# A change to a kernel

A Trainium2 kernel in raw Bass. Each change is traced through the code before it is run; then its result is given, and at the end why.

## The inputs

From the reference program:

~~~python
D_MODEL = 1024
BATCH = 1
SEQ = 1024
DEPTH = 2
DEC_BATCH = 8
DEC_SEQ = 16
PAST_LEN = 512
CHUNK = 64
N_ATTN_LAYERS = (DEPTH + 1) // 2
N_SSM_LAYERS = DEPTH // 2
EPS = 1e-6
F32 = jnp.float32
A_HEADS = 8
A_KV_HEADS = 2
A_GROUP = A_HEADS // A_KV_HEADS
HEAD_DIM = 64
A_WIDTH = A_HEADS * HEAD_DIM
KV_WIDTH = A_KV_HEADS * HEAD_DIM
WINDOW = 128
BAND_CHUNKS = WINDOW // CHUNK
ROPE_DIM = HEAD_DIM // 4
ROPE_THETA = 500000.0
ATTN_SCALE = HEAD_DIM ** -0.5
WIN_CACHE = min(WINDOW, PAST_LEN)
WIN_PROMPT = min(WINDOW, SEQ)
B_WIDTH = D_MODEL // 2
B_CONV = 3
AB_IN = A_WIDTH + 2 * KV_WIDTH + 3 * B_WIDTH
AB_OUT_IN = A_WIDTH + B_WIDTH
SSM_INNER = 2 * D_MODEL
SSM_HEADDIM = 64
SSM_HEADS = SSM_INNER // SSM_HEADDIM
SSM_GROUPS = 4
SSM_HPG = SSM_HEADS // SSM_GROUPS
SSM_STATE = 128
SSM_CONV = 4
SSM_GN = SSM_GROUPS * SSM_STATE
SSM_CONV_CH = SSM_INNER + 2 * SSM_GN
SSM_IN = 2 * SSM_INNER + 2 * SSM_GN + SSM_HEADS
D_FF = -(-8 * D_MODEL // (3 * 256)) * 256
def setup_inputs(seed: int = 0) -> dict:
    key = jax.random.key(seed)
    ks = jax.random.split(key, 26)
    NA, NS = N_ATTN_LAYERS, N_SSM_LAYERS
    def nrm(k, shape, scale):
        return jax.random.normal(k, shape, F32) * scale
    dt0 = jnp.exp(jax.random.uniform(ks[20], (NS, SSM_HEADS), F32, math.log(1e-3), math.log(1e-1)))
    return {
        'x_prompt': nrm(ks[0], (BATCH, SEQ, D_MODEL), 1.0),
        'x_sample': nrm(ks[1], (DEC_BATCH, DEC_SEQ, D_MODEL), 1.0),
        'cache_attn_k': nrm(ks[2], (NA, DEC_BATCH, WIN_CACHE, A_KV_HEADS, HEAD_DIM), 1.0),
        'cache_attn_v': nrm(ks[3], (NA, DEC_BATCH, WIN_CACHE, A_KV_HEADS, HEAD_DIM), 1.0),
        'state_sconv': nrm(ks[4], (NA, DEC_BATCH, B_CONV - 1, B_WIDTH), 1.0),
        'state_ssm_conv': nrm(ks[5], (NS, DEC_BATCH, SSM_CONV - 1, SSM_CONV_CH), 1.0),
        'state_ssm': nrm(ks[6], (NS, DEC_BATCH, SSM_HEADS, SSM_HEADDIM, SSM_STATE), 0.1),
        'norm_g': 1.0 + nrm(ks[7], (DEPTH, 4, D_MODEL), 0.05),
        'ab_w_in': nrm(ks[8], (NA, D_MODEL, AB_IN), D_MODEL ** -0.5),
        'ab_w_out': nrm(ks[9], (NA, AB_OUT_IN, D_MODEL), AB_OUT_IN ** -0.5),
        'attn_sinks': nrm(ks[10], (NA, A_HEADS), 0.5),
        'sconv_w': nrm(ks[11], (NA, B_CONV, B_WIDTH), B_CONV ** -0.5),
        'ssm_w_in': nrm(ks[12], (NS, D_MODEL, SSM_IN), D_MODEL ** -0.5),
        'ssm_conv_w': nrm(ks[13], (NS, SSM_CONV, SSM_CONV_CH), SSM_CONV ** -0.5),
        'ssm_conv_b': nrm(ks[14], (NS, SSM_CONV_CH), 0.02),
        'ssm_dt_bias': dt0 + jnp.log(-jnp.expm1(-dt0)),
        'ssm_a_log': jnp.log(jax.random.uniform(ks[15], (NS, SSM_HEADS), F32, 1.0, 16.0)),
        'ssm_d': 1.0 + nrm(ks[16], (NS, SSM_HEADS), 0.1),
        'ssm_norm_g': 1.0 + nrm(ks[17], (NS, SSM_INNER), 0.05),
        'ssm_w_out': nrm(ks[18], (NS, SSM_INNER, D_MODEL), SSM_INNER ** -0.5),
        'ffn_w_gate': nrm(ks[19], (DEPTH, D_MODEL, D_FF), D_MODEL ** -0.5),
        'ffn_w_up': nrm(ks[21], (DEPTH, D_MODEL, D_FF), D_MODEL ** -0.5),
        'ffn_w_down': nrm(ks[22], (DEPTH, D_FF, D_MODEL), D_FF ** -0.5),
    }
def setup_inputs(seed=0):
    import zlib
    import numpy as np
    out = dict(_drawn_inputs(seed))
    spreads = {}
    factors = {'attn_sinks': 8.0}
    for name, (base, spread) in spreads.items():
        noise = np.random.default_rng([zlib.crc32(name.encode()), seed]).standard_normal(out[name].shape)
        drawn = base * np.exp(spread * noise) if base else spread * noise
        out[name] = __import__('jax').numpy.asarray(drawn.astype(out[name].dtype))
    for name, factor in factors.items():
        out[name] = (out[name] * factor).astype(out[name].dtype)
    return out
~~~

## The kernel

This version passes the check below. Parts that the changes do not touch are left out, as marked.

~~~python
from contextlib import ExitStack
import numpy as np
import concourse.bass as bass
from concourse import mybir
F32, F16 = mybir.dt.float32, mybir.dt.float16
AF = mybir.ActivationFunctionType
ALU = mybir.AluOpType
AX_X = mybir.AxisListType.X
ds = bass.ds
P = 128
D, SEQ, STREAMS, STEP = 1024, 1024, 8, 16
T = SEQ + STREAMS * STEP
TT = T // P
BLOCKS, BW = 3, T // 3
BT = TT // BLOCKS
KD = D // P
HEADS, GROUP, HD, CHUNK = 8, 4, 64, 64
# ... lines 18 to 22 left out
SG, SHPG, SHD, SN = 4, 8, 64, 128
SHEADS = SG * SHPG
GW = SHPG * SHD
UNIT = KD * P
WSCALE = 64.0
EPS = 1e-6
MODEL_SCALE = 1.0 / D
# ... lines 30 to 35 left out
        self.nc, self.ctx = nc, ctx
# ... lines 37 to 52 left out
    def sbuf(self, name, shape, dtype, ctx=None):
        return (ctx or self.ctx).enter_context(self.nc.sbuf_tensor(name, shape, dtype))
    def psum(self, name, shape, ctx):
        return ctx.enter_context(self.nc.psum_tensor(name, shape, F32))
    def sem(self, name):
        self.stage_sems.append(self.nc.alloc_semaphore(name))
        return self.stage_sems[-1]
# ... lines 60 to 66 left out
    def load_weights(self, sp, u, i=0):
        if u >= self.starts[-1]:
            return
        (w, cols), start = self.segment_of(u)
        if u >= 2:
            sp.wait_ge(self.w_hi_ready, u - 1 + 2 * i)
            sp.wait_ge(self.w_lo_ready, u - 1 + 2 * i)
        src = w[ds(u - start + 2 * i, 1), :, :].rearrange("a p c -> (a p) c") if not isinstance(i, int) \
            else w[u - start + 2 * i, :, :]
        sp.dma_start(self.w_raw[:, u % 2, 0:cols], src).then_inc(self.w_loaded[u % 2], 16)
    def split_hi(self, act, u, i=0, acc=None, acc_value=None):
        if u >= self.starts[-1]:
            return
        cols = self.segment_of(u)[0][1]
        act.wait_ge(self.w_loaded[u % 2], 16 * (u // 2 + 1) + 16 * i)
        if acc is not None:
            act.wait_ge(acc, acc_value)
        self.nc.scalar.activation(self.w_hi[:, u % 2, 0:cols], self.w_raw[:, u % 2, 0:cols], AF.Copy,
                                  scale=WSCALE).then_inc(self.w_hi_ready, 1)
    def split_lo(self, dve, u, i=0, acc=None, acc_value=None):
        if u >= self.starts[-1]:
            return
        cols = self.segment_of(u)[0][1]
        if acc is not None:
            dve.wait_ge(acc, acc_value)
        dve.wait_ge(self.w_hi_ready, u + 1 + 2 * i)
        self.nc.vector.scalar_tensor_tensor(self.w_lo[:, u % 2, 0:cols], self.w_raw[:, u % 2, 0:cols], WSCALE,
                                            self.w_hi[:, u % 2, 0:cols], ALU.mult, ALU.subtract
                                            ).then_inc(self.w_lo_ready, 1)
# ... lines 96 to 98 left out
    def multiply(self, out, u, k_tiles, x_hi, x_lo, k0, cols, first, last, tile_ready=None):
        for k in range(k_tiles):
            if tile_ready is not None:
                tile_ready(k)
            wh = self.w_hi[:, u % 2, k * P:(k + 1) * P]
            wl = self.w_lo[:, u % 2, k * P:(k + 1) * P]
            xh, xl = x_hi[:, k0 + k, cols], x_lo[:, k0 + k, cols]
            self.nc.tensor.matmul(out, wh, xh, start=(first and k == 0), stop=False)
            self.nc.tensor.matmul(out, wh, xl, start=False, stop=False)
            mm = self.nc.tensor.matmul(out, wl, xh, start=False, stop=(last and k == k_tiles - 1))
        return mm
def blk(b):
    return slice(b * BW, (b + 1) * BW)
# ... lines 112 to 129 left out
def split_u(c, eng, split, s, u, i, last, acc, per=BLOCKS):
# ... lines 131 to 139 left out
        self.sum_ready, self.root_ready, self.inv_ready, self.spread_ready = (
            c.sem(f"{tag}_{x}") for x in ("sum_ready", "root_ready", "inv_ready", "spread_ready"))
        self.root = c.sbuf(tag + "_root", [P, len(blocks), BT], F32, ctx)
        self.inv = c.sbuf(tag + "_inv", [P, len(blocks), BT], F32, ctx)
    def sums(self, pe, b):
        for k, t in enumerate(tiles_of(b)):
            mm = pe.matmul(self.banks[b][:, BW + k:BW + k + 1], self.c.acc[:, t * P:(t + 1) * P],
                           self.c.ones[:, 0:1], start=True, stop=True)
        mm.then_inc(self.sum_ready, 1)
# ... lines 149 to 166 left out
    def __init__(self, c, ctx, tag, post, pre, x_in, x_out, banks, bufs, pool_lo=5, early=False, tail=False,
                 squares=True):
        self.c, self.post, self.pre, self.x_in, self.x_out, self.pool_lo = c, post, pre, x_in, x_out, pool_lo
# ... lines 170 to 172 left out
        self.squares = [] if not squares else SQ_EARLY if tail else [] if not pre else blocks[len(SQ_EARLY):] if early else blocks
        self.pool_x = not pre
        self.xr, self.sq, self.h = bufs
        self.slots = self.xr.shape[1] if post else 0
        self.ring = self.sq.shape[1]
        self.x_loaded = [[c.sem(f"{tag}_x_loaded{b}{k}") for k in range(2)] for b in range(BLOCKS)]
# ... lines 179 to 195 left out
    def load_x(self, sp, n):
        b, half = self.res[n], KD // 2
        for k in range(2):
            if n >= self.slots:
                self.x_done(sp, KD * (n - self.slots) + half * (k + 1))
            rows = slice(k * half, (k + 1) * half)
            sp.dma_start(self.xr[:, n % self.slots, rows], self.x_in[:, rows, blk(b)]).then_inc(self.x_loaded[b][k], 16)
# ... lines 203 to 209 left out
    def sync(self, sp, between=None):
# ... lines 211 to 258 left out
    def sums(self, pe, b):
        if b in self.squares:
            pe.wait_ge(self.sum_done, (KD - 1) * (self.squares.index(b) + 1))
        self.rms_x.sums(pe, b)
# ... lines 263 to 269 left out
    def in_turn(self, begin, root, finish, between=None):
# ... lines 271 to 313 left out
        def root(b):
            self.rms_x.inverses(dve, b)
# ... lines 316 to 355 left out
        def root(b):
            self.rms_x.roots(act, b)
# ... lines 358 to 384 left out
    def gpsimd(self, pool):
        g, c = self.c.nc.gpsimd, self.c
        def finish(b):
            for j in range(self.pool_lo):
                pool.wait_ge(self.hi_ready, KD * b + j + 1)
                g.tensor_tensor(c.x_lo[:, j, blk(b)], self.h[:, j], c.x_hi[:, j, blk(b)], ALU.subtract
                                ).then_inc(self.lo_pool, 1)
        if self.pre:
            self.in_turn(lambda b, tiles: self.add_squares(pool, b, tiles), lambda b: None, finish)
            return
        for b in self.res:
            self.add_x_pool(pool, b)
class Start:
    def __init__(self, c, ctx, tag, post, pre, x_in, x_out, y_banks, x_banks, bufs, early, pool_tiles, out=None):
# ... lines 399 to 402 left out
        self.squares = list(range(BLOCKS))
        self.xr, self.sq = bufs
        self.slots = self.xr.shape[1]
        self.x_loaded = [[c.sem(f"{tag}_x_loaded{b}{k}") for k in range(2)] for b in range(BLOCKS)]
        self.rms_y = Rms(c, ctx, tag + "_post", y_banks, self.res)
        self.scaled, self.x_ready, self.x_pool = (
            c.sem(f"{tag}_{x}") for x in ("scaled", "x_ready", "x_pool"))
        self.sq_ready, self.pair_ready, self.pair_used, self.root_ready = (
            c.sem(f"{tag}_{x}") for x in ("sq", "pair", "pair_used", "root"))
        self.hi_ready, self.lo_ready, self.factor_ready = (c.sem(f"{tag}_{x}") for x in ("hi", "lo", "factor"))
# ... lines 413 to 441 left out
    def sums(self, pe, b, i):
        n = self.squares.index(b)
        pe.wait_ge(self.pair_ready, KD // 2 * n + i + 1)
        if b == 2 and i == 0:
            pe.wait_ge(self.factor_ready, 1)
        pe.matmul(self.x_banks[b][:, 0:BW], self.c.ones, self.sq[:, KD * b + 2 * i], start=(i == 0), stop=(i == KD // 2 - 1)
                  ).then_inc(self.pair_used, 1)
# ... lines 449 to 494 left out
    def factor(self, dve, b):
        c, acc = self.c, self.c.acc[:, blk(b)]
        dve.wait_ge(self.root_ready, b + 1)
        c.nc.vector.reciprocal(acc, acc).then_inc(self.factor_ready, 1)
# ... lines 499 to 528 left out
    def square(self, act, b, j):
        self.c.nc.scalar.activation(self.sq[:, KD * b + j], self.c.y[:, j, blk(b)], AF.Square).then_inc(self.sq_ready, 1)
    def root(self, act, b):
        c = self.c
        act.wait_ge(self.pair_used, KD // 2 * (self.squares.index(b) + 1))
        c.nc.scalar.activation(c.acc[:, blk(b)], self.x_banks[b][:, 0:BW], AF.Sqrt, bias=c.eps[:, 1:2],
                               scale=MODEL_SCALE * WSCALE * WSCALE).then_inc(self.root_ready, 1)
# ... lines 536 to 563 left out
        pair = self.sq[:, KD * b + 2 * i]
        self.c.nc.gpsimd.tensor_tensor(pair, pair, self.sq[:, KD * b + 2 * i + 1], ALU.add).then_inc(self.pair_ready, 1)
    def gpsimd(self, pool):
        c = self.c
        for b in self.squares:
            for j in range(KD + 4):
                if b in self.res and j in self.pool_tiles:
                    n = self.res.index(b)
                    y = c.y[:, j, blk(b)]
                    pool.wait_ge(self.x_loaded[b][2 * j // KD], 16)
                    pool.wait_ge(self.scaled, KD * n + j + 1)
                    c.nc.gpsimd.tensor_tensor(y, y, self.xr[:, n % self.slots, j], ALU.add).then_inc(self.x_pool, 1)
                if j % 2 and j >= 3 and j // 2 - 1 < KD // 2:
                    self.add_pair(pool, b, j // 2 - 1)
class Ahead:
    def __init__(self, c, ctx, tag, post, pre, x_in, x_out, y_banks, x_banks, xr, slots, h, made, pool_lo, pool_tiles=()):
        self.c, self.post, self.pre, self.x_in, self.x_out = c, post, pre, x_in, x_out
        self.x_banks, self.xr, self.slots, self.h = x_banks, xr, slots, h
        self.pool_lo, self.pool_tiles = pool_lo, pool_tiles
        self.res = [BLOCKS - 1] if post else []
        self.squares = [b for b in range(BLOCKS) if b not in made]
        self.x_loaded = [[c.sem(f"{tag}_x_loaded{b}{k}") for k in range(2)] for b in range(BLOCKS)]
        if post:
            self.rms_y = Rms(c, ctx, tag + "_post", y_banks, self.res)
            self.scaled, self.x_ready, self.x_pool = (c.sem(f"{tag}_{x}") for x in ("scaled", "x_ready", "x_pool"))
        self.sq_ready, self.pair_ready, self.pair_used, self.root_ready, self.factor_ready = (
            c.sem(f"{tag}_{x}") for x in ("sq", "pair", "pair_used", "root", "factor"))
        self.h_ready, self.hi_ready, self.lo_pool, self.lo_dve = (
            c.sem(f"{tag}_{x}") for x in ("h", "hi", "lo_pool", "lo_dve"))
# ... lines 593 to 601 left out
    def load_x(self, sp, b, into):
        half = KD // 2
        for k in range(2):
            rows = slice(k * half, (k + 1) * half)
            sp.dma_start(into[:, rows], self.x_in[:, rows, blk(b)]).then_inc(self.x_loaded[b][k], 16)
# ... lines 607 to 617 left out
    def sums(self, pe, b):
        n = self.squares.index(b)
        for i in range(KD // 2):
            pe.wait_ge(self.pair_ready, KD // 2 * n + i + 1)
            pe.matmul(self.x_banks[b][:, 0:BW], self.c.ones, self.slot(b, 2 * i), start=(i == 0),
                      stop=(i == KD // 2 - 1)).then_inc(self.pair_used, 1)
# ... lines 624 to 644 left out
    def square(self, act, b, tiles):
        n = self.squares.index(b)
        for j in tiles:
            self.x_done(act, b, j + 1)
            if n >= 2:
                act.wait_ge(self.pair_used, KD // 2 * (n - 2) + j // 2 + 1)
            self.c.nc.scalar.activation(self.slot(b, j), self.c.y[:, j, blk(b)], AF.Square).then_inc(self.sq_ready, 1)
    def root(self, act, b):
        c = self.c
        act.wait_ge(self.pair_used, KD // 2 * (self.squares.index(b) + 1))
        c.nc.scalar.activation(c.acc[:, blk(b)], self.x_banks[b][:, 0:BW], AF.Sqrt, bias=c.eps[:, 0:1],
                               scale=MODEL_SCALE).then_inc(self.root_ready, 1)
    def high(self, act, b):
        for j in range(KD):
            act.wait_ge(self.h_ready, KD * b + j + 1)
            self.c.nc.scalar.copy(self.c.x_hi[:, j, blk(b)], self.h[:, j]).then_inc(self.hi_ready, 1)
# ... lines 661 to 697 left out
    def factor(self, dve, b):
        acc, n = self.c.acc[:, blk(b)], self.squares.index(b)
        dve.wait_ge(self.root_ready, n + 1)
        self.c.nc.vector.reciprocal(acc, acc).then_inc(self.factor_ready, 1)
        dve.wait_ge(self.factor_ready, n + 1)
# ... lines 703 to 712 left out
    def low(self, dve, b):
        c = self.c
        for j in range(self.pool_lo, KD):
            dve.wait_ge(self.hi_ready, KD * b + j + 1)
            c.nc.vector.tensor_tensor(c.x_lo[:, j, blk(b)], self.h[:, j], c.x_hi[:, j, blk(b)], ALU.subtract
                                      ).then_inc(self.lo_dve, 1)
# ... lines 719 to 735 left out
    def add_pairs(self, pool, b, pairs):
        n = self.squares.index(b)
        for i in pairs:
            pool.wait_ge(self.sq_ready, KD * n + 2 * i + 2)
            pair = self.slot(b, 2 * i)
            self.c.nc.gpsimd.tensor_tensor(pair, pair, self.slot(b, 2 * i + 1), ALU.add).then_inc(self.pair_ready, 1)
    def low_pool(self, pool, b):
        c = self.c
        for j in range(self.pool_lo):
            pool.wait_ge(self.hi_ready, KD * b + j + 1)
            c.nc.gpsimd.tensor_tensor(c.x_lo[:, j, blk(b)], self.h[:, j], c.x_hi[:, j, blk(b)], ALU.subtract
                                      ).then_inc(self.lo_pool, 1)
    def gpsimd(self, pool):
# ... lines 749 to 757 left out
        for j in self.pool_tiles:
            b = self.res[0]
            y = c.y[:, j, blk(b)]
            pool.wait_ge(self.x_loaded[b][2 * j // KD], 16)
            pool.wait_ge(self.scaled, j + 1)
            c.nc.gpsimd.tensor_tensor(y, y, self.xr[:, j], ALU.add).then_inc(self.x_pool, 1)
# ... lines 764 to 767 left out
def lead_buffers(c, ctx, tag, slots=2, ring=4, h=True):
    xr = c.sbuf(tag + "_xr", [P, slots, KD, BW], F32, ctx) if slots else None
    return xr, c.sbuf(tag + "_sq", [P, ring, BW], F32, ctx), c.sbuf(tag + "_h", [P, KD, BW], F32, ctx) if h else None
def stage_qkv(c, block, a, s):
    nc, n, rot = c.nc, 6, 5
    with ExitStack() as ctx:
        tables = c.sbuf("rope_tables", [P, 2, T], F32, ctx)
        raw = c.sbuf("qkv_raw", [P, 3, BW], F32, ctx)
# ... lines 776 to 783 stand in the diff
                                                     ("qkv_acc", "qkv_raw_ready", "qkv_swapped", "v_ready"))
        cos_done, sin_done, rope_done = c.sem("rope_cos"), c.sem("rope_sin"), c.sem("rope_done")
        def q_parts(j, b):
            lo, hi = b * BW // CHUNK, min((b + 1) * BW, SEQ) // CHUNK
            parts = [(c.q_prompt[:, lo:hi, j, :], 0, (hi - lo) * CHUNK)]
            if b == BLOCKS - 1:
                parts.append((c.q_stream[:, :, j, :], (hi - lo) * CHUNK, BW))
# ... lines 791 to 807 stand in the diff
            sp.dma_start(a["kv_prompt"][0], c.k[:, SEQ - P:SEQ]).then_inc(c.kv_stored, 16)
            sp.dma_start(a["kv_prompt"][1], c.v[:, SEQ - P:SEQ]).then_inc(c.kv_stored, 16)
            sp.dma_start(a["kv_sample"][0], c.k[:, SEQ:T]).then_inc(c.kv_stored, 16)
            sp.dma_start(a["kv_sample"][1], c.v[:, SEQ:T]).then_inc(c.kv_stored, 16)
        @block.tensor
        def _(pe):
            def swap(m):
                pe.wait_ge(raw_ready, m + 1)
                if m >= 3:
# ... lines 817 to 829 stand in the diff
                c.weights_split(pe, s + j)
# ... lines 831 to 888 stand in the diff
    def streams(shift, n=STEP):
        rest = view[:, SEQ + hist:SEQ + hist + STREAMS * (STEP + hist)]
        return rest.rearrange("p (s t) -> p s t", s=STREAMS)[:, :, shift:shift + n]
# ... lines 892 to 898 stand in the diff
    products = [(j, kind, b) for j in range(n) for kind in range(kinds) for b in range(BLOCKS)]
    steps = [("prompt", n) for n in range(SEQ // CHUNK)] + [("stream", n) for n in range(STREAMS)]
    with ExitStack() as ctx:
        cache = c.sbuf("kv_cache", [P, 2, STREAMS, P], F32, ctx)
# ... lines 903 to 908 left out
        ps_s = [c.psum(f"scores{g}", [P, 512], ctx) for g in range(2)]
        ps_p = [c.psum(f"prob_t{n}", [P, 512], ctx) for n in range(2)]
        ps_v = c.psum("vals_t", [P, 512], ctx)
        ps_o = c.psum("attn_out", [P, 512], ctx)
        cache_loaded, sinks_loaded, neg_ready = c.sem("cache_loaded"), c.sem("sinks_loaded"), c.sem("neg_sinks_ready")
        s_ready, max_ready, cap_ready, negm_ready, sinkm_ready, exp_ready, sinke_ready = (
            c.sem("at_" + x) for x in ("scores", "max", "scaled", "negm", "sinkm", "exp", "sinke"))
        den_ready, inv_ready, prob_ready, pt_ready, pta_copied, ptb_copied = (
            c.sem("at_" + x) for x in ("den", "inv", "prob", "pt", "pta_copied", "ptb_copied"))
        v_ready, v_copied, o_ready, out_ready, hi_ready, lo_ready = (
            c.sem("at_" + x) for x in ("vt", "v_copied", "o", "out", "hi", "lo"))
        out = c.sbuf("attn_out_sb", [P, 2, 256], F32, ctx)
        conv = c.sbuf("conv", [P, 2, T], F32, ctx)
        gate = c.sbuf("gate_c", [P, T], F32, ctx)
        u = c.sbuf("conv_in", [P, n, XW], F32, ctx)
        taps = c.sbuf("sconv_taps", [P, 3, n], F32, ctx)
        gated = c.sbuf("gated", [P, 3, BW], F32, ctx)
        bank = [c.psum(f"cv{b}", [P, 512], ctx) for b in range(2)]
        hist_loaded, zeroed, taps_loaded = c.sem("shist_loaded"), c.sem("shist_zeroed"), c.sem("staps_loaded")
# ... lines 928 to 933 stand in the diff
        def split_behind(eng, split, m):
            if m % BLOCKS == BLOCKS - 1:
                split(eng, s + m // BLOCKS + 2, 0, acc_ready, m + 1)
        def shape(step):
            kind, n = step
            if kind == "stream":
# ... lines 940 to 942 left out
        def token(step):
            kind, n = step
            return SEQ + STEP * n if kind == "stream" else CHUNK * n
# ... lines 946 to 968 left out
        def _(pe):
# ... lines 970 to 1032 left out
            def project(ms):
                for m in ms:
                    c.weights_split(pe, s + m // BLOCKS)
                    if m >= 2:
                        j, kind, b = products[m - 2]
# ... lines 1038 to 1055 left out
        def _(dve):
# ... lines 1057 to 1059 left out
            def front(i):
                step = steps[i]
                nq, units, rows, na, nb = shape(step)
                kind = 1 if step[0] == "stream" else 0
                nu, p = 2 * units, i % 2
                dve.wait_ge(s_ready, i + 1)
                for g in range(2):
                    src = ps_s[g][0:rows, 0:192 * units].rearrange("p (w k) -> p w k", w=units)[:, :, 0:na + nb]
                    ins = nc.vector.reduce_max(small[0:rows, p, 0, g * units:(g + 1) * units], src, AX_X)
# ... lines 1069 to 1073 left out
                nc.vector.tensor_tensor(small[0:rows, p, 2, 0:nu], small[0:rows, p, 1, 0:nu],
                                        neg_sinks[0:rows, kind, 0:nu], ALU.min).then_inc(negm_ready, 1)
                dve.wait_ge(negm_ready, i + 1)
                nc.vector.tensor_tensor(small[0:rows, p, 3, 0:nu], small[0:rows, p, 2, 0:nu],
                                        sinks[0:rows, kind, 0:nu], ALU.add).then_inc(sinkm_ready, 1)
                dve.wait_ge(v_ready, i + 1)
                if i >= 2:
                    dve.wait_ge(o_ready, i - 1)
                if step[0] == "prompt":
                    ins = nc.vector.tensor_copy(vals[0:na, p, 0, :], ps_v[0:na, 0:P])
                if nb:
                    ins = nc.vector.tensor_copy(vals[0:nb, p, 1, :], ps_v[0:nb, P:2 * P])
                ins.then_inc(v_copied, 1)
            def probabilities(i):
# ... lines 1088 to 1091 left out
                nc.vector.tensor_tensor(small[0:rows, p, 5, 0:nu], small[0:rows, p, 4, 0:nu], small[0:rows, p, 3, 0:nu],
                                        ALU.add).then_inc(den_ready, 1)
                dve.wait_ge(den_ready, i + 1)
                nc.vector.reciprocal(small[0:rows, p, 5, 0:nu], small[0:rows, p, 5, 0:nu]).then_inc(inv_ready, 1)
# ... lines 1096 to 1109 left out
            def copy_out(i):
                nq = shape(steps[i])[0]
                dve.wait_ge(o_ready, i + 1)
                if i >= 2:
                    dve.wait_ge(lo_ready, i - 1)
                nc.vector.tensor_copy(out[:, i % 2, 0:4 * nq], ps_o[:, 0:4 * nq]).then_inc(out_ready, 1)
            def convolve(j):
# ... lines 1117 to 1121 left out
                for tap in range(3):
                    if tap:
                        dve.wait_ge(tap_done, 6 * j + 2 * tap)
                    for dst, seq in zip(outs, (prompt, streams)):
                        if tap == 0:
                            ins = nc.vector.tensor_scalar(dst, seq(0), taps[:, 0, j:j + 1], None, ALU.mult)
                        else:
                            ins = nc.vector.scalar_tensor_tensor(dst, seq(tap), taps[:, tap, j:j + 1], dst,
                                                                 ALU.mult, ALU.add)
                        ins.then_inc(tap_done, 1)
            def products_read(ms):
                for m in ms:
                    j, kind, b = products[m]
                    src = bank[m % 2]
                    lo, hi = b * BW, min((b + 1) * BW, SEQ)
# ... lines 1137 to 1143 stand in the diff
                            nc.vector.scalar_tensor_tensor(
                                sequences(u[:, j, :], 2)[1](2),
                                src[:, SEQ - 2 * BW:BW].rearrange("p (s t) -> p s t", s=STREAMS), 1 / WSCALE,
# ... lines 1147 to 1153 stand in the diff
                        nc.vector.scalar_tensor_tensor(gated[:, b, :], src[:, 0:BW], 1 / WSCALE,
                                                       conv[:, j % 2, blk(b)], ALU.mult, ALU.mult
                                                       ).then_inc(gated_ready, 1)
                    split_behind(dve, c.split_lo, m)
            nc.vector.memset(u[:, :, 0:2], 0.0).then_inc(zeroed, 1)
# ... lines 1159 to 1173 left out
        def _(act):
            def front(i):
# ... lines 1176 to 1181 left out
                for n in range(nu):
                    w = n % units
                    ins = nc.scalar.activation(prob[0:rows, p, n, 0:na + nb],
# ... lines 1185 to 1187 left out
                ins.then_inc(exp_ready, 1)
# ... lines 1189 to 1198 left out
            def split_out(i):
                nq, t0, p = shape(steps[i])[0], token(steps[i]), i % 2
                act.wait_ge(out_ready, i + 1)
                nc.scalar.copy(c.cat_hi[:, 0:4, t0:t0 + nq],
                               out[:, p, 0:4 * nq].rearrange("p (t q) -> p t q", t=4)).then_inc(hi_ready, 1)
            def products_read(ms):
                for m in ms:
                    j, kind, b = products[m]
                    if kind == 0:
                        act.wait_ge(acc_ready, m + 1)
                        if j >= 1:
                            act.wait_ge(u_ready, 4 * (j - 1) + (b + 1 if b < 2 else 4))
                        nc.scalar.mul(gate[:, blk(b)], bank[m % 2][:, 0:BW], 1 / WSCALE).then_inc(gate_ready, 1)
# ... lines 1212 to 1225 left out
        def _(pool):
            def attention(i):
                nq, t0 = shape(steps[i])[0], token(steps[i])
                pool.wait_ge(hi_ready, i + 1)
                nc.gpsimd.tensor_tensor(c.cat_lo[:, 0:4, t0:t0 + nq],
                                        out[:, i % 2, 0:4 * nq].rearrange("p (t q) -> p t q", t=4),
# ... lines 1232 to 1241 stand in the diff
                    attention(i - 1)
                convolution(now(i)[1])
    return lo_ready, gated_lo, hist_stored, 16 * (n + 1)
def stage_project_y(c, block, tag, s, per, k_tiles, x_hi, x_lo, post, x_in, x_out, made=None, squares=True, mixed=None):
    nc = c.nc
    steps = KD * per // 2
    tiles = 2 // per
    end = s + KD * per
    with ExitStack() as ctx:
        sq = c.sbuf(tag + "_sq", [P, 3, BW], F32, ctx)
        bank = [c.psum(f"{tag}{b}", [P, 512], ctx) for b in range(3)]
        last_bank = bank if per == 2 else [c.psum(f"{tag}_last{b}", [P, 512], ctx) for b in range(3)]
        early = Lead(c, ctx, tag + "_tail", post, None, x_in, x_out,
                     [c.psum(f"{tag}_tail{b}", [P, 512], ctx) for b in RES_EARLY],
                     lead_buffers(c, ctx, tag + "_tail", 1, 2, False), tail=True, squares=False)
        acc_ready, y_ready, sq_ready, sum_done = (c.sem(f"{tag}_{x}") for x in ("acc", "y", "sq", "sum"))
        if squares:
# ... lines 1259 to 1261 left out
            xsq_ready, pair_ready, pair_used, root_ready = (c.sem(f"{tag}_{x}") for x in ("xsq", "pair", "pair_used", "root"))
# ... lines 1263 to 1278 left out
        def _(pe):
            def last_step(i):
                n = 3 * tiles * i
                for b in range(BLOCKS):
                    for j in range(2):
# ... lines 1284 to 1291 left out
                        if j == 0:
                            pe.wait_ge(sq_ready, n - 2 + b)
                        c.multiply((last_bank if j else bank)[b][:, 0:BW], s + j + 2 * i, k_tiles, x_hi, x_lo,
                                   0 if per == 1 else j * k_tiles, blk(b), begins, per == 1 or j == 1, midway
                                   ).then_inc(acc_ready, 1)
                for k in range(KD // 2 if squares else 0):
                    pe.wait_ge(pair_ready, k + 1)
                    pe.matmul(x_bank[:, 0:BW], c.ones, x_sq[:, 2 * k], start=(k == 0), stop=(k == KD // 2 - 1)
                              ).then_inc(pair_used, 1)
# ... lines 1301 to 1323 left out
        def _(act):
            def last_step(i):
# ... lines 1326 to 1343 left out
                if squares:
                    act.wait_ge(pair_used, KD // 2)
                    nc.scalar.activation(c.acc[:, blk(0)], x_bank[:, 0:BW], AF.Sqrt, bias=c.eps[:, 0:1],
                                         scale=MODEL_SCALE).then_inc(root_ready, 1)
# ... lines 1348 to 1426 left out
        lead = Lead(c, ctx, "end", (1, 3), None, x_in, a["y_out"], banks, lead_buffers(c, ctx, "end", 1, 4, False), early=True)
# ... lines 1428 to 1445 left out
def stage_gate_up(c, block, tag, s, mid_hi, mid_lo, post, pre, x_in, x_out, early, out=None):
    nc = c.nc
    with ExitStack() as ctx:
        gate = c.sbuf(tag + "_gate", [P, 3, BW], F32, ctx)
        mid = c.sbuf(tag + "_mid", [P, 3, BW], F32, ctx)
        bank = [c.psum(f"{tag}{b}", [P, 512], ctx) for b in range(8)]
        late_hi, late_lo = (x[:, FT - 18:FT, :].rearrange("p j t -> p (j t)").bitcast(F32) for x in (mid_hi, mid_lo))
        xr = late_hi[:, 0:2 * KD * BW].rearrange("p (a j t) -> p a j t", a=2, j=KD)
        sq = late_lo[:, 0:BLOCKS * KD * BW].rearrange("p (k t) -> p k t", k=BLOCKS * KD)
        lead = Start(c, ctx, tag + "_lead", post, pre, x_in, x_out, bank[3:6], [bank[6], bank[7], bank[6]], (xr, sq), early,
                     () if early else (1, 3, 5), out)
        acc_ready, scaled, sil_ready, gate_ready, mid_ready, hi_ready, lo_ready = (
            c.sem(f"{tag}_{x}") for x in ("acc", "scaled", "sil", "gate", "mid", "hi", "lo"))
# ... lines 1459 to 1508 left out
            def high(i, b):
                act.wait_ge(mid_ready, b + 1 + 3 * i)
                nc.scalar.copy(mid_hi[:, ds(i, 1), blk(b)], mid[:, b, :].unsqueeze(1)).then_inc(hi_ready, 1)
# ... lines 1512 to 1583 left out
def feed_forward(c, block, tag, s, layer, x_in, x_mid, x_out, early, out=None, squares=True):
# ... lines 1585 to 1592 left out
        shape = [P, TT, SHEADS]
# ... lines 1594 to 1602 left out
        self.rows_loaded, self.acc_ready, self.sums_ready = c.sem("ssm_rows_loaded"), c.sem("dt_acc"), c.sem("dt_sums")
# ... lines 1604 to 1610 left out
        dta, by_s, self.neg_a, rows = (mem[:, lo:hi] for lo, hi in zip(ends, ends[1:]))
        self.dta = dta.rearrange("p (t h) -> p t h", t=TT)
        self.by_s = by_s.rearrange("p (t h) -> p t h", t=STREAMS)
        self.rows = rows.rearrange("p (k h) -> p k h", k=3)
# ... lines 1615 to 1631 left out
    def sums(self, pe):
        c, n, np_ = self.c, TT * SHEADS, SEQ // P * SHEADS
        pe.wait_ge(self.da_ready, 2)
        da = self.flat(self.dta)
        pe.matmul(self.ps_cum[:, 0:np_], c.tri_incl, da[:, 0:np_], start=True, stop=True)
        pe.matmul(self.ps_cum[:, np_:n], c.tri_block, da[:, np_:n], start=True, stop=True)
        pe.matmul(self.ps_tot[:, 0:np_], c.ones, da[:, 0:np_], start=True, stop=True)
        pe.matmul(self.ps_tot[:, np_:n], c.block_ones, da[:, np_:n], start=True, stop=True)
        pe.matmul(self.ps_str[:, 0:STREAMS * SHEADS], c.ones, self.flat(self.by_s), start=True, stop=True
                  ).then_inc(self.sums_ready, 1)
# ... lines 1642 to 1646 left out
        bias = self.rows[:, 0, :].unsqueeze(1).to_broadcast([P, TT, SHEADS])
# ... lines 1648 to 1716 left out
        bias = sb("bias", [P, SG * n_conv])
        gains = sb("gains", [P, SG * 4])
# ... lines 1719 to 1727 left out
        sq = flat[:, 0:3 * BW].rearrange("p (b n) -> p b n", b=3)
        SLOTS = 4
        state = sb("state", [P, SLOTS, GW])
        ssq, root, inv = sb("ssq", [P, TT]), sb("root", [P, TT]), sb("inv", [P, TT])
# ... lines 1732 to 1740 left out
        lead = Ahead(c, ctx, "dt_lead", (0, 3), (1, 0), x_in, x_out, conv_bank, [None, ps_yd, ps_st], xr, slots,
                     early[:, 4 * BW:(4 + KD) * BW].rearrange("p (j t) -> p j t", j=KD), (0,), 4, (5, 7))
        dt = Dt(c, s - 1, m, [ps_yo, ps_yd, ps_st, ps_x], *(
            x[:, :, :, :].rearrange("p a h t -> p (a h t)") for x in (seg_in, e)))
        sem = lambda name: c.sem("ss_" + name)
        small_loaded, conv_acc, out_acc, y_zeroed = (sem(x) for x in ("small_loaded", "conv_acc", "out_acc", "y_zeroed"))
        pad_ready, hist_put, hist_kept, tap_done, xbc_ready = (
            sem(x) for x in ("pad", "hist_put", "hist_kept", "tap", "xbc"))
# ... lines 1749 to 1756 left out
        root_ready, inv_ready, yn_ready, t_ready, ghi_ready, glo_ready = (
            sem(x) for x in ("root_ready", "inv_ready", "yn", "t", "ghi", "glo"))
# ... lines 1759 to 1762 left out
        block = ctx.enter_context(nc.Block())
        def chunk(t):
            return slice(t * P, (t + 1) * P)
        def wait_ge(engine, semaphore, value):
            if not isinstance(value, int) or value > 0:
                engine.wait_ge(semaphore, value)
# ... lines 1769 to 2439 left out
        c.x_hi, c.x_lo = c.sbuf("x_hi", [P, KD, T], F16), c.sbuf("x_lo", [P, KD, T], F16)
# ... lines 2441 to 2591 left out
~~~

## The check

Each version is built for the chip and then run in the instruction-level simulator with its race detector on. The run must end, and the outputs must be finite and agree with the reference within bounds. A version can fail by a data race, a semaphore race, a deadlock, NaN or inf, wrong values, a read of memory that it has not written, or a refusal by the build. The simulator fills memory that was never written with NaN and refuses most reads of bytes that still belong to an earlier tile.

## Change 1, to the kernel above

~~~diff
--- before.py
+++ after.py
@@ -776,8 +776,12 @@
         part = c.sbuf("rope_parts", [P, 2, 2, BW], F32, ctx)
         bank = [c.psum(f"qkv{b}", [P, 512], ctx) for b in range(3)]
         swapped = [c.psum(f"swapped{b}", [P, 512], ctx) for b in range(3)]
-        lead = Lead(c, ctx, "n0_lead", None, (0, 0), a["x"], None, swapped,
-                    lead_buffers(c, ctx, "n0", 0), pool_lo=2)
+        sum_bank = [c.psum(f"n0_sum{b}", [P, 512], ctx) for b in range(2)]
+        squares = c.sbuf("n0_sq", [P, BLOCKS * KD, BW], F32, ctx)
+        x_loaded = [[c.sem(f"n0_x_loaded{b}{k}") for k in range(2)] for b in range(BLOCKS)]
+        hi_ready, lo_ready, sq_ready, pair_ready, pair_used, root_ready, factor_ready, scaled = (
+            c.sem("n0_" + x) for x in ("hi", "lo", "sq", "pair", "pair_used", "root", "factor", "tables"))
+        gains_loaded = c.sem("gains_loaded")
         tables_loaded = c.sem("tables_loaded")
         consts_loaded, eps_set = c.sem("consts_loaded"), c.sem("eps_set")
         acc_ready, raw_ready, swap_ready, v_ready = (c.sem(x) for x in
@@ -791,17 +795,22 @@
             return parts
         @block.sync
         def _(sp):
-            def constants_and_weights(b):
-                if b == 0:
-                    sp.dma_start(c.consts[:, :], a["consts"]).then_inc(consts_loaded, 16)
-                    sp.dma_start(c.gains[:, :], a["norm_g"]).then_inc(consts_loaded, 16)
-                    c.load_weights(sp, 0)
-                if b == 1:
-                    c.load_weights(sp, 1)
-            lead.sync(sp, constants_and_weights)
+            def load_x(b, k):
+                rows = slice(k * KD // 2, (k + 1) * KD // 2)
+                sp.dma_start(c.y[:, rows, blk(b)], a["x"][:, rows, blk(b)]).then_inc(x_loaded[b][k], 16)
+            sp.dma_start(c.gains[:, :], a["norm_g"]).then_inc(gains_loaded, 16)
+            load_x(0, 0)
+            c.load_weights(sp, 0)
+            load_x(0, 1)
+            load_x(1, 0)
+            load_x(1, 1)
+            c.load_weights(sp, 1)
+            load_x(2, 0)
+            load_x(2, 1)
             c.load_weights(sp, 2)
+            sp.dma_start(c.consts[:, :], a["consts"]).then_inc(consts_loaded, 16)
+            sp.dma_start(tables[:, :, :], a["rope"]).then_inc(tables_loaded, 16)
             c.load_weights(sp, 3)
-            sp.dma_start(tables[:, :, :], a["rope"]).then_inc(tables_loaded, 16)
             load_ring(c, sp, s, s + n)
             sp.wait_ge(rope_done, 3 * rot)
             sp.wait_ge(v_ready, 3)
@@ -817,13 +826,21 @@
                     pe.wait_ge(sin_done, m - 2)
                 pe.matmul(swapped[m % 3][:, 0:BW], c.swap, raw[:, m % 3, :], start=True,
                           stop=True).then_inc(swap_ready, 1)
-            def first_unit(b, part, hook):
-                if part == 0:
-                    c.multiply(bank[b][:, 0:BW], s, KD, c.x_hi, c.x_lo, 0, blk(b), True, True, hook
-                               ).then_inc(acc_ready, 1)
-            pe.wait_ge(consts_loaded, 32)
+            def sums(b):
+                def hook(k):
+                    if k % 2 == 0:
+                        return
+                    pe.wait_ge(pair_ready, KD // 2 * b + k // 2 + 1)
+                    if b == 2:
+                        pe.wait_ge(root_ready, 1)
+                    pe.matmul(sum_bank[b % 2][:, 0:BW], c.ones, squares[:, KD * b + k - 1], start=(k == 1),
+                              stop=(k == KD - 1)).then_inc(pair_used, 1)
+                return hook
             c.weights_split(pe, s)
-            lead.tensor(pe, first_unit)
+            for b in range(BLOCKS):
+                c.multiply(bank[b][:, 0:BW], s, KD, c.x_hi, c.x_lo, 0, blk(b), True, True,
+                           lambda k: pe.wait_ge(lo_ready, KD * b + k + 1)).then_inc(acc_ready, 1)
+            pe.wait_ge(consts_loaded, 16)
             swap(0)
             swap(1)
             for j in range(1, n):
@@ -831,58 +848,118 @@
                 for b in range(BLOCKS):
                     m = 3 * j + b
                     pe.wait_ge(raw_ready, m - 2)
-                    c.multiply(bank[b][:, 0:BW], s + j, KD, c.x_hi, c.x_lo, 0, blk(b), True, True
-                               ).then_inc(acc_ready, 1)
+                    c.multiply(bank[b][:, 0:BW], s + j, KD, c.x_hi, c.x_lo, 0, blk(b), True, True,
+                               sums(b) if j == 1 else None).then_inc(acc_ready, 1)
                     if m <= 3 * rot:
                         swap(m - 1)
         @block.scalar
         def _(act):
+            def high(b, tiles):
+                for k in tiles:
+                    act.wait_ge(x_loaded[b][2 * k // KD], 16)
+                    nc.scalar.activation(c.x_hi[:, k, blk(b)], c.y[:, k, blk(b)], AF.Copy, scale=c.gain(0, 0, k)
+                                         ).then_inc(hi_ready, 1)
+            def square(b):
+                for k in range(KD):
+                    nc.scalar.activation(squares[:, KD * b + k], c.y[:, k, blk(b)], AF.Square).then_inc(sq_ready, 1)
+            def root(b):
+                act.wait_ge(pair_used, KD // 2 * (b + 1))
+                nc.scalar.activation(c.acc[:, blk(b)], sum_bank[b % 2][:, 0:BW], AF.Sqrt, bias=c.eps[:, 0:1],
+                                     scale=MODEL_SCALE).then_inc(root_ready, 1)
+            def evacuate(j, b):
+                m = 3 * j + b
+                act.wait_ge(acc_ready, m + 1)
+                if m >= 3:
+                    act.wait_ge(swap_ready, m - 2)
+                    act.wait_ge(cos_done, m - 2)
+                nc.scalar.mul(raw[:, b, :], bank[b][:, 0:BW], 1 / WSCALE).then_inc(raw_ready, 1)
+            act.wait_ge(gains_loaded, 16)
+            high(0, range(0, 4))
+            c.split_hi(act, 0)
+            high(0, range(4, KD))
+            square(0)
+            high(1, range(KD))
+            c.split_hi(act, 1)
+            square(1)
+            high(2, range(KD))
+            evacuate(0, 0)
+            evacuate(0, 1)
+            square(2)
+            evacuate(0, 2)
+            c.split_hi(act, s + 2, 0, acc_ready, 3)
             act.wait_ge(eps_set, 2)
-            lead.scalar(act, lambda: (c.split_hi(act, 0), c.split_hi(act, 1)))
-            for j in range(n):
-                for b in range(BLOCKS):
-                    m = 3 * j + b
-                    act.wait_ge(acc_ready, m + 1)
-                    if j < rot:
-                        if m >= 3:
-                            act.wait_ge(swap_ready, m - 2)
-                            act.wait_ge(cos_done, m - 2)
-                        nc.scalar.mul(raw[:, b, :], bank[b][:, 0:BW], 1 / WSCALE).then_inc(raw_ready, 1)
-                    else:
-                        nc.scalar.mul(c.v[:, blk(b)], bank[b][:, 0:BW], 1 / WSCALE).then_inc(v_ready, 1)
+            for b in range(BLOCKS):
+                root(b)
+            for j in range(1, n):
+                for b in range(BLOCKS if j < rot else 0):
+                    evacuate(j, b)
                 c.split_hi(act, s + j + 2, 0, acc_ready, 3 * (j + 1))
         @block.vector
         def _(dve):
+            def low(b, tiles):
+                for k in tiles:
+                    dve.wait_ge(hi_ready, KD * b + k + 1)
+                    nc.vector.scalar_tensor_tensor(c.x_lo[:, k, blk(b)], c.y[:, k, blk(b)], c.gain(0, 0, k),
+                                                   c.x_hi[:, k, blk(b)], ALU.mult, ALU.subtract).then_inc(lo_ready, 1)
+            def factor(b):
+                acc = c.acc[:, blk(b)]
+                dve.wait_ge(root_ready, b + 1)
+                nc.vector.reciprocal(acc, acc).then_inc(factor_ready, 1)
+                dve.wait_ge(factor_ready, b + 1)
+                for k in range(2):
+                    nc.vector.tensor_tensor(tables[:, k, blk(b)], tables[:, k, blk(b)], acc, ALU.mult).then_inc(scaled, 1)
+            def rope(j, b):
+                m = 3 * j + b
+                parts = q_parts(j, b) if j < rot - 1 else [(c.k[:, blk(b)], 0, BW)]
+                dve.wait_ge(raw_ready, m + 1)
+                dve.wait_ge(scaled, 2 * (b + 1))
+                if m >= 2:
+                    dve.wait_ge(rope_done, m - 1)
+                nc.vector.tensor_tensor(part[:, 0, m % 2, :], raw[:, b, :], tables[:, 0, blk(b)],
+                                        ALU.mult).then_inc(cos_done, 1)
+                dve.wait_ge(swap_ready, m + 1)
+                nc.vector.tensor_tensor(part[:, 1, m % 2, :], swapped[b][:, 0:BW], tables[:, 1, blk(b)],
+                                        ALU.mult).then_inc(sin_done, 1)
+                dve.wait_ge(cos_done, m + 1)
+                dve.wait_ge(sin_done, m + 1)
+                for out, lo, hi in parts:
+                    x, y = (part[:, k, m % 2, lo:hi] for k in range(2))
+                    if len(out.shape) == 3:
+                        x, y = (z.rearrange("p (n t) -> p n t", n=out.shape[1]) for z in (x, y))
+                    ins = nc.vector.tensor_tensor(out, x, y, ALU.add)
+                ins.then_inc(rope_done, 1)
             nc.vector.memset(c.eps[:, 0:1], EPS).then_inc(eps_set, 1)
             nc.vector.memset(c.eps[:, 1:2], EPS * WSCALE * WSCALE).then_inc(eps_set, 1)
-            dve.wait_ge(consts_loaded, 32)
-            lead.vector(dve, lambda: (c.split_lo(dve, 0), c.split_lo(dve, 1)))
+            dve.wait_ge(gains_loaded, 16)
+            low(0, range(0, 4))
+            c.split_lo(dve, 0)
+            low(0, range(4, KD))
+            low(1, range(KD))
+            c.split_lo(dve, 1)
+            low(2, range(KD))
+            c.split_lo(dve, s + 2, 0, acc_ready, 3)
             dve.wait_ge(tables_loaded, 16)
-            for j in range(n):
-                for b in range(BLOCKS if j < rot else 0):
-                    m = 3 * j + b
-                    parts = q_parts(j, b) if j < rot - 1 else [(c.k[:, blk(b)], 0, BW)]
-                    dve.wait_ge(raw_ready, m + 1)
-                    if m >= 2:
-                        dve.wait_ge(rope_done, m - 1)
-                    nc.vector.tensor_tensor(part[:, 0, m % 2, :], raw[:, b, :], tables[:, 0, blk(b)],
-                                            ALU.mult).then_inc(cos_done, 1)
-                    dve.wait_ge(swap_ready, m + 1)
-                    nc.vector.tensor_tensor(part[:, 1, m % 2, :], swapped[b][:, 0:BW], tables[:, 1, blk(b)],
-                                            ALU.mult).then_inc(sin_done, 1)
-                    dve.wait_ge(cos_done, m + 1)
-                    dve.wait_ge(sin_done, m + 1)
-                    for out, lo, hi in parts:
-                        x, y = (part[:, k, m % 2, lo:hi] for k in range(2))
-                        if len(out.shape) == 3:
-                            x, y = (z.rearrange("p (n t) -> p n t", n=out.shape[1]) for z in (x, y))
-                        ins = nc.vector.tensor_tensor(out, x, y, ALU.add)
-                    ins.then_inc(rope_done, 1)
-                c.split_lo(dve, s + j + 2, 0, acc_ready, 3 * (j + 1))
+            dve.wait_ge(sq_ready, BLOCKS * KD)
+            for j in range(rot):
+                for b in range(BLOCKS):
+                    if j == 0:
+                        factor(b)
+                    rope(j, b)
+                if j:
+                    c.split_lo(dve, s + j + 2, 0, acc_ready, 3 * (j + 1))
+            for b in range(BLOCKS):
+                dve.wait_ge(acc_ready, 3 * rot + b + 1)
+                nc.vector.scalar_tensor_tensor(c.v[:, blk(b)], bank[b][:, 0:BW], 1 / WSCALE, c.acc[:, blk(b)],
+                                               ALU.mult, ALU.mult).then_inc(v_ready, 1)
+            c.split_lo(dve, s + rot + 2, 0, acc_ready, 3 * n)
         @block.gpsimd
         def _(pool):
-            lead.gpsimd(pool)
-    return rope_done, v_ready
+            for b in range(BLOCKS):
+                for k in range(0, KD, 2):
+                    pool.wait_ge(sq_ready, KD * b + k + 2)
+                    pair = squares[:, KD * b + k]
+                    nc.gpsimd.tensor_tensor(pair, pair, squares[:, KD * b + k + 1], ALU.add).then_inc(pair_ready, 1)
+    return rope_done, v_ready, factor_ready
 def sequences(view, hist):
     def prompt(shift):
         return view[:, shift:shift + SEQ]
@@ -892,7 +969,7 @@
     return prompt, streams
 def by_stream(view):
     return view[:, SEQ:T].rearrange("p (s t) -> p s t", s=STREAMS)
-def stage_mixer(c, block, a, s, rope_done, of_v):
+def stage_mixer(c, block, a, s, rope_done, of_v, factor_ready):
     nc = c.nc
     scale = HD ** -0.5
     n, kinds = 4, 3
@@ -928,6 +1005,8 @@
         acc_ready, gate_ready, u_ready, tap_done, gated_ready, gated_hi, gated_lo = (
             c.sem("cv_" + x) for x in ("acc", "gate", "u", "tap", "gated", "hi", "lo"))
         hist_stored = c.sem("shist_stored")
+        twice = c.sbuf("factor_twice", [P, T], F32, ctx)
+        twice_ready, gate_scaled, conv_scaled = (c.sem("cv_" + x) for x in ("twice", "gate_scaled", "conv_scaled"))
         def now(i):
             ms = list(range(len(products) * i // (len(steps) + 1), len(products) * (i + 1) // (len(steps) + 1)))
             return ms[:1], ms[1:]
@@ -1137,7 +1216,7 @@
                     if kind:
                         dve.wait_ge(acc_ready, m + 1)
                     if kind == 1:
-                        dve.wait_ge(gate_ready, BLOCKS * j + b + 1)
+                        dve.wait_ge(gate_scaled, BLOCKS * j + b + 1)
                         nc.vector.scalar_tensor_tensor(u[:, j, 2 + lo:2 + hi], src[:, 0:hi - lo], 1 / WSCALE,
                                                        gate[:, lo:hi], ALU.mult, ALU.mult).then_inc(u_ready, 1)
                         if b == BLOCKS - 1:
@@ -1147,7 +1226,7 @@
                                 by_stream(gate[:, :]), ALU.mult, ALU.mult).then_inc(u_ready, 1)
                             convolve(j)
                     if kind == 2:
-                        dve.wait_ge(tap_done, 6 * (j + 1))
+                        dve.wait_ge(conv_scaled, BLOCKS * j + b + 1)
                         n_th = BLOCKS * j + b
                         if j:
                             dve.wait_ge(gated_lo, n_th - 2)
@@ -1232,10 +1311,24 @@
                                         c.cat_hi[:, 0:4, t0:t0 + nq], ALU.subtract).then_inc(lo_ready, 1)
             def convolution(ms):
                 for j, kind, b in (products[m] for m in ms):
+                    if kind == 0:
+                        pool.wait_ge(gate_ready, BLOCKS * j + b + 1)
+                        nc.gpsimd.tensor_tensor(gate[:, blk(b)], gate[:, blk(b)], twice[:, blk(b)], ALU.mult
+                                                ).then_inc(gate_scaled, 1)
+                    if kind == 1 and b == BLOCKS - 1:
+                        pool.wait_ge(tap_done, 6 * (j + 1))
+                        for part in map(blk, range(BLOCKS)):
+                            nc.gpsimd.tensor_tensor(conv[:, j % 2, part], conv[:, j % 2, part], c.acc[:, part],
+                                                    ALU.mult).then_inc(conv_scaled, 1)
                     if kind == 2:
                         pool.wait_ge(gated_hi, BLOCKS * j + b + 1)
                         nc.gpsimd.tensor_tensor(c.cat_lo[:, 4 + j, blk(b)], gated[:, b, :],
                                                 c.cat_hi[:, 4 + j, blk(b)], ALU.subtract).then_inc(gated_lo, 1)
+            for b in range(BLOCKS):
+                pool.wait_ge(factor_ready, b + 1)
+                nc.gpsimd.tensor_tensor(twice[:, blk(b)], c.acc[:, blk(b)], c.acc[:, blk(b)], ALU.mult
+                                        ).then_inc(twice_ready, 1)
+            pool.wait_ge(twice_ready, BLOCKS)
             for i in range(len(steps) + 1):
                 convolution(now(i)[0])
                 if i >= 1:
~~~

### Trace

1. Hunks in order.
   - Setup: `Lead` "n0_lead" goes. New are `sum_bank` (2 PSUM banks), `squares` [P, 24, 384] F32, `x_loaded`, eight "n0_" semaphores and `gains_loaded`.
   - Sync: x goes straight into `c.y`; gains, weights, constants and tables are reordered.
   - Tensor: unit 0 waits on `lo_ready`; the sums of squares move into the j = 1 products through `sums(b)`.
   - Scalar: `high`, `square`, `root`, `evacuate`, with a new hand-written order.
   - Vector: `low`, `factor`, `rope` with scaled tables; v is now evacuated here.
   - Pool: pair adds in `squares`.
   - Return and signature: `factor_ready` is passed to the mixer.
   - Mixer: `twice`, `gate_scaled`, `conv_scaled`; Pool scales `gate` and `conv`, and DVE waits on the results.

2. Space. The PSUM of the qkv stage is 3 `bank` + 3 `swapped` + 2 `sum_bank` = 8 tensors of one 2 KiB bank, which equals the 8 banks per partition. In SBUF, `squares` adds 24·384·4 = 36864 bytes, and the old ring of 4 (6144) and h (12288) go. The total cannot be formed because persistent allocations are left out.

3. Loads. `load_x(b, k)` writes rows 4k to 4k+3 of `c.y` and adds 16 to `x_loaded[b][k]`. `high` waits on `x_loaded[b][2 * k // KD]`: k = 0..3 gives 0, k = 4..7 gives 1. Each semaphore has one DMA, and its full 16 means that the data has landed. ACT and DVE both wait `gains_loaded` 16 before using `c.gain`. DVE reads `c.y` only after `hi_ready` KD·b+k+1, whose instruction waited on the same DMA. Every input here is written before its read.

4. Unit 0 on PE. The hook waits `lo_ready` 8b+k+1; `low` issues 24 increments in order b, k. First trip 1, middle (b=1, k=3) 12, last 24. `low(0, 0..3)`, then `split_lo(dve, 0)`, needs `w_hi_ready` 1. ACT gives that after `high(0, 0..3)` and before the rest. DVE's `split_lo(dve, 1)` needs `w_hi_ready` 2, given after `high(1)` and before `square(1)`. No cycle arises, so `acc_ready` reaches 3.

5. ACT up to the roots. `evacuate(0, 0..2)` wait `acc_ready` 1, 2, 3 and raise `raw_ready` to 1, 2, 3. `split_hi(act, s + 2, 0, acc_ready, 3)` waits on PE's first three products, the weight load and, through SP, the earlier splits; these are available. `square` reaches `sq_ready` 24 in all, and Pool turns that into `pair_ready` 12 without waiting on PE. ACT then issues `for b in range(BLOCKS): root(b)`, which waits `pair_used` 4, 8, 12. Only after all three does it reach `for j in range(1, n)` and `evacuate(1, 0)`.

6. Who gives `pair_used` 12? The PE hook of `sums(b)` adds 4 per block while j = 1: m = 3 gives 4, m = 4 gives 8, m = 5 gives 12. Does PE reach m = 5 while ACT still stands at `root(2)`? PE in order:
   - `swap(0)`, `swap(1)`: `raw_ready` 1 and 2, met.
   - m = 3: waits `raw_ready` 1, multiplies, `pair_used` 4. Then `swap(2)` waits `raw_ready` 3, met by `evacuate(0, 2)`.
   - m = 4: waits `raw_ready` 2, multiplies, `pair_used` 8. Since 4 <= 15, `swap(m - 1)` is `swap(3)`, whose first line is `pe.wait_ge(raw_ready, m + 1)` with m = 3: `raw_ready` 4.
   - m = 5 stands after that wait.

7. Can anything else raise `raw_ready` to 4? The semaphore is incremented only in `evacuate`; the fourth increment is `evacuate(1, 0)`. ACT issues that after `root(2)`, which needs `pair_used` 12. PE supplies counts 9 to 12 only in the products of m = 5, behind `swap(3)`. The Trainium skill's TensorE page says MATMULs start and complete in program order, and its PSUM page says the ScalarE queue is strict FIFO. Neither side can pass its wait. Is the swap perhaps outside the inner loop? The printed `if m <= 3 * rot:` stands at the level of the multiply inside `for b`. The cycle is closed: PE at `raw_ready` 4 with value 3, ACT at `pair_used` 12 with value 8.

8. Did the removed order have this cycle? There, the sums went through `lead.tensor` before `swap(0)`, and ACT finished `lead.scalar` before its evacuations, so the j = 1 products fed no ACT wait. The cycle comes from moving the sums behind the swaps.

9. Sum banks. `sum_bank[b % 2]` at b = 2 reuses bank 0, which `root(0)` reads; `if b == 2: pe.wait_ge(root_ready, 1)` orders it. ACT writes `c.acc`, and DVE's reciprocal waits `root_ready` b+1. No earlier conflict is found. A pair is added in place only after `sq_ready` 8b+k+2 and read by PE after its `pair_ready`.

10. DVE meanwhile: `factor(0)`, `rope(0, 0)`, `factor(1)` and `rope(0, 1)` can proceed on `root_ready` 1 and 2. `factor(2)` then waits `root_ready` 3, which is behind `root(2)`. It joins the stall and frees nobody.

11. Mixer. Pool writes `twice` after `factor_ready` 1..3, then waits `twice_ready` 3. `gate` passes `gate_ready`, `gate_scaled`, `u_ready`. `conv` passes `tap_done` 6(j+1), then three `conv_scaled`; DVE asks 3j+b+1. The counts agree: last trip 12 against 12. All new Pool operands are SBUF, which is legal. The main DVE loop and the call site of `stage_mixer` are left out, so full freedom from cycles there is not shown; it lies behind the stall in any case.

12. Weighing. The wait cycle of steps 6 and 7 depends on no timing: the fixed orders of PE and ACT contain it. No certain race, unwritten read or refusal was found ahead of it; the SBUF total remains unformed. The forecast is a deadlock in the qkv stage, PE at `swap(3)` and ACT at `root(2)`.

Verdict before the run: it deadlocks (chance of passing: 3 in 100).

### Result

The version deadlocked.

~~~text
DeadlockException: Deadlock detected!
simulate(): machine quiescent with 10 timeline(s) still parked — deadlock:
  Core 0: ACT waits for PE, PE waits for ACT.
  The program has branches, so an instruction said to be still to come may never run.
  Core 0: ACT is stuck at I-750 (Activation, kernel.py:867): n0_pair_used (Sem116) is 8 and must be >= 12. PE I-284 (Matmult, kernel.py:836) would add 1, but comes 6 instructions after I-276, where PE is stuck; 3 more instructions would add to it.
  Core 0: PE is stuck at I-276 (EventSemaphore, just before kernel.py:827): qkv_raw_ready (Sem125) is 3 and must be >= 4. ACT I-754 (Activation, kernel.py:875) would add 1, but comes 2 instructions after I-750, where ACT is stuck; 11 more instructions would add to it.
  Core 0: SP is stuck at I-78 (EventSemaphore, just before kernel.py:76): w_hi_ready (Sem102) is 3 and must be >= 4. ACT I-765 (Activation, kernel.py:84) would add 1, but comes 8 instructions after I-750, where ACT is stuck; 91 more instructions would add to it.
  Core 0: PL is stuck at I-3866 (TensorTensor, kernel.py:1329): n0_factor (Sem118) is 2 and must be >= 3. DVE I-903 (Reciprocal, kernel.py:907) would add 1, but DVE is stuck at 
~~~

## Trying a fix

Steps 6 and 7 of the trace found this fault: ACT at `root(2)` has `n0_pair_used` 8 of 12, and PE at `swap(3)` has `qkv_raw_ready` 3 of 4. The repair must issue `evacuate(1, 0)` before `root(2)`; reordering ACT alone keeps the moved sums.

~~~diff
--- before.py
+++ after.py
@@ -889,8 +889,8 @@
             c.split_hi(act, s + 2, 0, acc_ready, 3)
             act.wait_ge(eps_set, 2)
-            for b in range(BLOCKS):
-                root(b)
             for j in range(1, n):
                 for b in range(BLOCKS if j < rot else 0):
+                    if j == 1:
+                        root(b)
                     evacuate(j, b)
                 c.split_hi(act, s + j + 2, 0, acc_ready, 3 * (j + 1))
~~~

ACT now alternates `root(b)` and `evacuate(1, b)`. `evacuate(1, 0)` needs `acc_ready` 4, `swap_ready` 1 and `cos_done` 1; `root(0)` lets DVE supply the last. `raw_ready` 4 then frees `swap(3)`, and m = 5 brings `pair_used` to 12. No count changes, and no space is added. The remaining risk is the mixer, never reached so far: its new Pool waits interleave with DVE and ACT orders that are partly left out. Chance of passing: 77 in 100.

The patched version passed the check.

The run confirms that the reordered ACT list ends the deadlock and that the mixer's new waits complete with the outputs in bounds; the patched version was not run on a chip. It cures the fault and removes no wait. `root(1)` now also follows `evacuate(1, 0)`, and so its `cos_done` wait, which the cycle did not require. "must issue `evacuate(1, 0)` before `root(2)`" is too strong: by the code, moving `swap(3)` behind product m = 5 would do too; not run. "The mixer, never reached so far" is false for Pool: the failing run's message has it at the third `twice` product, waiting for `n0_factor` 3, so it had passed the first two waits of the mixer.

## Why change 1 failed

Each engine takes its own list in order, and a wait blocks what follows it; the message shows this, since in its lines for ACT, PE and SP it places the missing increment after the instruction at which its engine is stuck. Before the change, PE ran `lead.tensor` before `swap(0)` and ACT ran `lead.scalar` before its evacuations, so no swap stood between the sums and the roots. The Trainium skill's page on hangs names an unsatisfiable set of semaphore waits as a usual cause, so a chip would hang as well.

The trace in hindsight. The forecast of a deadlock was right, and steps 6 and 7 decided it. Step 8 rested in part on left-out lines of `Lead`; the printed old code does show the order of the calls. Its clause that the j = 1 products fed no ACT wait is false: the old evacuations waited for the `acc_ready` of those products. What holds is that they fed no wait of the roots. Step 10 is borne out by `n0_factor` at 2 with Pool waiting for 3. The open doubt of step 2, the SBUF total, is answered by the failing run, since each version is built before it is simulated and this one reached the simulator. The doubt of step 11, the mixer's unseen parts, was not settled by the failing run; the patched version keeps those allocations and mixer lines, and it passed the check.

To carry over. When work that another engine waits for is moved to a later place in an engine's list, write the lists of all engines involved in order. Check that no such instruction stands behind a wait whose increment, directly or through other engines, comes only after a wait for that instruction.
